# A change to a kernel

A Trainium2 kernel in raw Bass. Each change is traced through the code before it is run; then its result is given, and at the end why.

## The inputs

From the reference program:

~~~python
D_MODEL = 1024
BATCH = 1
SEQ = 1024
DEPTH = 2
HEAD_DIM = 64
Q_HEADS = 8
KV_HEADS = 2
GROUP = Q_HEADS // KV_HEADS
ATTN_WIDTH = Q_HEADS * HEAD_DIM
KV_WIDTH = KV_HEADS * HEAD_DIM
WINDOW = 128
BLOCK = 128
POOL_WIDTH = D_MODEL - ATTN_WIDTH
POOL_WINDOWS = (2, 4, 8, 16)
POOL_GROUPS = len(POOL_WINDOWS)
POOL_GC = POOL_WIDTH // POOL_GROUPS
EVEN_IN = ATTN_WIDTH + 2 * KV_WIDTH + ATTN_WIDTH + POOL_WIDTH + POOL_WIDTH
EVEN_MIX = ATTN_WIDTH + POOL_WIDTH
CONV_WIDTH = D_MODEL
CONV_K = 31
ODD_IN = 3 * CONV_WIDTH
EPS = 1e-6
NEG = -1e30
N_EVEN = (DEPTH + 1) // 2
N_ODD = DEPTH // 2
DEPTH_2 = 1
N_META = 16
D_MIX = D_MODEL
D_ATTN = D_MIX // 2
N_ATTN_HEADS = D_ATTN // HEAD_DIM
D_CONV = D_MIX - D_ATTN
N_CONV_GROUPS = D_CONV // HEAD_DIM
CONV_WIDTH_2 = 3
D_FF = 4 * D_MODEL
Q_BLOCK = 128
EPS_2 = 1e-5
NEG_INF = -1e30
D_IN_PROJ = 3 * D_ATTN + N_ATTN_HEADS + 3 * D_CONV
_drawn_inputs = setup_inputs
def setup_inputs(seed=0):
    out = dict(first_inputs(seed))
    for name, value in second_inputs(seed + 1).items():
        if name != "x":
            out[name + "_2"] = value
    return out
def setup_inputs(seed=0):
    import zlib
    import numpy as np
    out = dict(_drawn_inputs(seed))
    spreads = {}
    factors = {'a_sinks': 3.003,
     'c_ln_b': 3.596,
     'norm_mix_g_2': 3.249,
     'out_norm_g_2': 40.784,
     'norm_mlp_g_2': 12.432,
     'final_norm_g_2': 19.163}
    for name, (base, spread) in spreads.items():
        noise = np.random.default_rng([zlib.crc32(name.encode()), seed]).standard_normal(out[name].shape)
        drawn = base * np.exp(spread * noise) if base else spread * noise
        out[name] = __import__('jax').numpy.asarray(drawn.astype(out[name].dtype))
    for name, factor in factors.items():
        out[name] = (out[name] * factor).astype(out[name].dtype)
    return out
~~~

## The kernel

This version passes the check below. Parts that the changes do not touch are left out, as marked.

~~~python
from contextlib import ExitStack
import concourse.bass as bass
from concourse import mybir
ALU = mybir.AluOpType
ACT = mybir.ActivationFunctionType
AX = mybir.AxisListType
F32 = mybir.dt.float32
F32R = mybir.dt.float32r
BF16 = mybir.dt.bfloat16
I32 = mybir.dt.int32
P = 128
S = 1024
D = 1024
KD = D // P
# ... lines 15 to 24 left out
TAPS = 31
# ... lines 26 to 40 left out
OUT0, IN1, OUT1, IN2 = "out0", "in1", "out1", "in2"
# ... lines 42 to 46 left out
WORDER = [C_IN0 + n for n in ORDER0]
P_OUT0 = (len(WORDER), len(WORDER) + KD)
WORDER += 2 * list(range(C_OUT0, C_IN1))
P_IN1A = len(WORDER)
# ... lines 51 to 62 left out
P_IN2A = len(WORDER)
# ... lines 64 to 113 left out
JOBS += [(OUT1, k, 0) for k in range(KD)]
JOBS += [(N_G, g, 1) for g in range(KD)]
JOBS += [(IN2, c, 0) for c in range(8)]
JOBS += [(OUT1, k, 1) for k in range(KD)]
JOBS += [(IN2, c, 0) for c in range(17, 21)]
JOBS += [(IN2, c, 1) for c in (*range(8), *range(17, 21))]
JOB = {job: n for n, job in enumerate(JOBS)}
SUM_AT = [[P_IN1A + n for n in range(8, 16)] + [P_IN1B + n for n in (0, 1, 2, 3, 3, 4, 5, 6, 7, 8, 8, 9)]
          + [P_GATEA + n for n in range(8)] + [P_IN1C, P_IN1C + 1],
          [P_IN1C + n for n in range(3, 6)] + [P_OUT1A + n for n in (0, 1, 2, 2, 3, 4, 5, 5, 6, 7)]
          + [P_GATEB + n for n in (0, 1, 2, 2, 3, 4, 5, 5, 6, 7)] + [P_IN2A + n for n in (0, 1, 2, 2, 3, 4, 5)]]
assert [len(at) for at in SUM_AT] == [TAPS - 1, TAPS - 1]
MOVED = 1 + [p >= P_GATEB + 7 for p in SUM_AT[1]].index(True)
# ... lines 127 to 130 left out
USE_MLP = USE0 + 18 + len(REST) + KD
X_IN0, X_OUT0, X_IN1, X_OUT1, X_IN2, X_MLP = 0, (8, 16), (24, 32), (40, 56), (48, 64), 72
G_PRE0, G_POST0, G_PRE1, G_POST1, G_DWB, G_LNG, G_LNB, G_MIX, G_OUTN, G_MLP = range(10)
NGAIN = 10
NW = 3
N_PRE0, N_MLP = range(2)
H_POST0, H_PRE1, H_LN, H_POST1, H_MIX = range(5)
# ... lines 138 to 145 stand in the diff
        self.sem = sem
        self.n = 0
    def by(self, ins):
        self.n += 1
        ins.then_inc(self.sem, 1)
        return self.n
def pieces(lo, hi):
# ... lines 153 to 156 left out
def build(nc, x, meta, weights, gains, taps, pool_w, pool_scale, conv_w, b_f, sinks, final_g, out):
    with ExitStack() as ctx:
# ... lines 159 to 169 left out
        X = fixed("X", [P, KD, S])
# ... lines 171 to 216 left out
        G1 = at("G1", [P, KD, TAPS - 1 + S], area)
        YG = at("YG", [P, KD, S], area + 33728)
# ... lines 219 to 221 left out
        TAPW = at("TAPW", [P, KD, TAPS], area + 74688)
        ONES = at("ONES", [P, P], o_dist)
        XMT = G1[0:META, 1, TAPS - 1:]
# ... lines 225 to 303 left out
        PS = ctx.enter_context(nc.psum_tensor("PS", [P, 8 * HALF], F32))
# ... lines 305 to 312 left out
        def bank(b, n=1):
            return PS[:, b * HALF:(b + n) * HALF]
# ... lines 315 to 326 left out
        x_hi = sem("x_hi")
        x_split = sem("x_split")
# ... lines 329 to 355 left out
        h_added = [sem("sq_added_a"), sem("sq_added_b")]
# ... lines 357 to 361 left out
        h_scaled = [sem("x_scaled_a"), sem("x_scaled_b")]
# ... lines 363 to 478 left out
        def w_low(*which):
            return P_END + W_LOWS.index(which) + 1
        def x_high(*which):
            return X_MLP + HIGHS.index(which) + 1
        def x_low(*which):
            return X_MLP + LOWS.index(which) + 1
# ... lines 485 to 493 left out
        def made2(c, q):
            return len(PRODUCTS) + 7 * c + order_at(c).index(q) + 1
        def accumulated(c, q):
            return USE_MLP + 4 * c + next(i for i, qs in enumerate(paired_at(c)) if q in qs) + 1
        def acc(j, q):
            n = next(i for i, qs in enumerate(PAIRED) if q in qs)
            half = PAIRED[n].index(q)
# ... lines 501 to 530 left out
        def tokens(h):
            return slice(h * HALF, (h + 1) * HALF)
        def conv_out(h):
            return slice(0, HALF) if h == 0 else slice(TAPS - 1 + HALF, TAPS - 1 + S)
        def taps_of(h):
            return [*range(1, TAPS), 0] if h == 0 else list(range(TAPS))
# ... lines 537 to 541 left out
            n = JOB[job]
            eng.wait_ge(bank_free[n % 4], n // 4 + 1)
        def freed_by(ins, job):
            ins.then_inc(bank_free[JOB[job] % 4], 1)
        def tap_acc(q):
            return SSUMH[1] if q == 0 else SQH[:, 1, 0, :]
        def tap_buffer(h, i, q):
            moved = h == 1 and i >= MOVED
# ... lines 550 to 557 stand in the diff
            return bank((6, 4)[c % 2] if c < 8 else 6)[:, 0:LB]
        def slot_queries(eng, h):
            c, e = divmod(h, 2)
            own, other = slice(HD * e, HD * (e + 1)), slice(HD * (1 - e), HD * (2 - e))
            eng.wait_ge(kq_lo, 2 * c + 2)
            eng.dma_start(QQ[e][own, :].bitcast(F32), QH2[own, :].bitcast(F32)).then_inc(slot_in[e], 16)
            eng.dma_start(QQ[e][other, :].bitcast(F32), QH2[own, :].bitcast(F32)).then_inc(slot_in[e], 16)
# ... lines 565 to 567 left out
        def _(sp):
# ... lines 569 to 575 left out
            def keep_x(k):
                if k == 0:
                    sp.wait_ge(x_split, X_IN2[1] + KD)
                sp.dma_start(XD[:, k, :], X[:, k, :]).then_inc(x_kept, 16)
# ... lines 580 to 624 left out
            for p in range(1, P_IN2B + 6):
                load(p)
                if 6 <= p < 10:
                    sp.wait_ge(squared, KD)
                    sp.wait_ge(x_split, X_IN0 + KD)
                    sp.dma_start(XD0[:, 2 * p - 12:2 * p - 10, :], X[:, 2 * p - 12:2 * p - 10, :]).then_inc(x_kept, 16)
                k = p - P_OUT0[0] - 3
                if 0 <= k < KD:
# ... lines 633 to 635 left out
                    sp.dma_start(X[:, k, :], XD0[:, k, :]).then_inc(x_back, 16)
# ... lines 637 to 659 left out
            sp.dma_start(X[:, 0:4, :], XD[:, 0:4, :]).then_inc(x_back, 16)
            sp.dma_start(X[:, 4:8, :], XD[:, 4:8, :]).then_inc(x_back, 16)
# ... lines 662 to 684 left out
            sp.wait_ge(t_sum, SUMS.index((3, 3)) + 1)
# ... lines 686 to 697 left out
            def load_op(gr, r):
                if gr >= 1:
                    sp.wait_ge(a_hi, highs_done(TILES.index((gr - 1, r)), 0))
# ... lines 701 to 709 left out
            def load_h(m):
# ... lines 711 to 717 left out
                sp.dma_start(HT[t][:], HKEPT[:, 2 * j + e, tokens(half)]).then_inc(x_in[t], 16)
# ... lines 719 to 766 left out
        def _(pool):
# ... lines 768 to 830 left out
            def add_tap(h, i, q):
                pool.wait_ge(tap_product, 2 * TAPS * h + 2 * i + q + 1)
# ... lines 833 to 858 left out
            def sums(n):
# ... lines 860 to 862 left out
                if n == 1:
                    pool.wait_ge(x_kept, 16 * (4 + 2 * KD))
                    pool.wait_ge(t_sum, SUMS.index((3, 3)) + 1)
# ... lines 866 to 875 left out
            def low_sums(n):
                for i in range(2):
                    pool.wait_ge(ws_hi, 4 * n + 2 * i + 2)
                    two = slice(2 * i, 2 * i + 2)
# ... lines 880 to 940 left out
            def sums_v(i):
# ... lines 942 to 962 left out
                for h in range(2):
                    two = slice(2 * h, 2 * h + 2)
                    pool.wait_ge(ws_hi, 4 * NP + 2 * i + h + 1)
                    g.tensor_tensor(VSL[e][:, two], VS[e][:, two], VSH[e][:, two].bitcast(F32),
# ... lines 967 to 989 left out
        def _(pe):
# ... lines 991 to 1006 left out
            def chunk(p, x_ready, meta=False, hooks=None):
# ... lines 1008 to 1012 left out
                for k in range(KD):
                    for hook in (hooks or {}).get(k, ()):
                        hook()
                    pe.wait_ge(x_split, x_ready + k + 1)
# ... lines 1017 to 1025 left out
            def half_job(p, job, x_ready=None, hooks=()):
# ... lines 1027 to 1029 left out
                if n >= 4:
                    wait_freed(pe, JOBS[n - 4])
                for k in range(KD):
                    for at_k, hook in hooks:
                        if at_k == k:
                            hook()
                    if x_ready is not None:
                        pe.wait_ge(x_split, x_ready + k + 1)
# ... lines 1038 to 1044 stand in the diff
                if before is not None:
                    wait_freed(pe, before)
                parts = ((ring(job)[:, 0:LA], 0, LA), (beyond(job[1]), LA, LA + LB))
                for k in range(KD):
# ... lines 1049 to 1071 stand in the diff
            def norm_sum(n, ssum=SSUM):
                pe.wait_ge(consts, 7)
                pe.wait_ge(sq_added, (KD - 1) * (n + 1))
                for b in range(NB):
                    m = nc.tensor.matmul(bank(6)[0:8, 0:P], COLSEL[:, 7 - b:15 - b], ssum[:, b * P:(b + 1) * P],
                                         start=b == 0, stop=b == NB - 1, skip_group_check=True)
                m.then_inc(n_sum, 1)
# ... lines 1079 to 1084 left out
            def half_sum(h, e):
                pe.wait_ge(h_added[h], (KD - 1) * (e + 1))
                for b in range(4):
                    m = nc.tensor.matmul(bank(4 + h)[0:8, 0:P], COLSEL[:, 7 - b:15 - b], SSUMH[h][:, b * P:(b + 1) * P],
                                         start=b == 0, stop=b == 3, skip_group_check=True)
                m.then_inc(h_sum[h], 1)
            def half_wide(h, e):
                pe.wait_ge(h_inv[h], e + 1)
                for b in range(4):
                    m = nc.tensor.matmul(bank(4 + h)[:, b * P:(b + 1) * P], ROWSEL[:, b, :], RTH[h][:],
                                         start=True, stop=True, skip_group_check=True)
                m.then_inc(h_wide[h], 1)
            def block0():
# ... lines 1098 to 1105 left out
                def pool_mix(g):
                    if g == 0:
                        pe.wait_ge(evacuated, USE0 + 18)
                    elif g == 1:
                        pe.wait_ge(s0_max, UNITS0)
                    elif g == 2:
# ... lines 1112 to 1192 left out
            def mean1(h):
                for c in range(KD):
                    if c in SUM_GROUPS:
                        pe.wait_ge(group_ready, 2 * h + SUM_GROUPS.index(c) + 1)
                    else:
                        pe.wait_ge(cf_ready[h], CONV_GROUPS[h].index(6 if (h, c) == (1, 0) else c) + 1)
# ... lines 1199 to 1207 left out
            def out0():
# ... lines 1209 to 1211 left out
                for k in range(KD):
                    hooks = {0: ((4, lambda: half_sum(0, H_POST0)),), 4: ((5, lambda: half_sum(0, H_PRE1)),)}.get(k, ())
                    half_job(P_OUT0[1] + k, (OUT0, k, 1), X_OUT0[1] if k == 0 else None, hooks)
                    if k == 0:
                        half_wide(0, H_POST0)
                    if k == 4:
                        half_wide(0, H_PRE1)
            def in1():
                for i in range(2 * KD):
                    hooks = {0: ((4, lambda: half_sum(1, H_POST0)),),
                             4: ((5, lambda: half_sum(1, H_PRE1)),)}.get(i, ())
                    half_job(P_IN1A + i, ((N_B, N_A)[i % 2], GLU_ORDER[i // 2], 0), X_IN1[0] if i == 0 else None, hooks)
                    if i == 0:
                        half_wide(1, H_POST0)
                    if i == 4:
                        half_wide(1, H_PRE1)
                for i in range(10):
                    half_job(P_IN1B + i, ((N_B, N_A)[i % 2], GLU_ORDER[i // 2], 1), X_IN1[1] if i == 0 else None)
                for k in range(KD):
                    half_job(P_GATEA + k, (N_G, k, 0))
                mean1(0)
                for i in range(6):
                    hooks = {2: ((7, lambda: half_sum(0, H_LN)),), 3: ((5, lambda: half_wide(0, H_LN)),)}.get(i, ())
                    half_job(P_IN1C + i, ((N_A, N_B)[LAST_GLU[i][1]], LAST_GLU[i][0], 1), None, hooks)
            def out1_in2():
# ... lines 1237 to 1250 stand in the diff
                    half_job(P_OUT1B + k, (OUT1, k, 1), X_OUT1[1] if k == 0 else None)
                for c in range(4):
                    hooks = {0: ((6, lambda: half_sum(1, H_POST1)),), 3: ((KD + 1, lambda: half_sum(1, H_MIX)),)}.get(c, ())
                    key_job(P_KA + c, (IN2, 17 + c, 0), (IN2, 16 + c if c else 6, 0), hooks)
                    if c == 0:
                        half_wide(1, H_POST1)
                half_wide(1, H_MIX)
                for i, c in enumerate((*range(8), *range(17, 21))):
                    half_job(P_IN2B + i, (IN2, c, 1), X_IN2[1] if i == 0 else None)
# ... lines 1260 to 1394 left out
            def product(n, q):
# ... lines 1396 to 1404 left out
                elif q == 2:
                    if n < 2:
                        pe.wait_ge(evacuated, USE_MLP)
                    else:
                        pe.wait_ge(ff_copied, COPIES.index((n, 1)) + 1)
# ... lines 1410 to 1442 left out
                for k in range(4):
                    if n == 0:
                        if q == 1:
                            pe.wait_ge(x_split, x_low(0, k))
                        elif q == 2:
                            pe.wait_ge(x_split, x_low(0, 4 + k))
                        elif q == 5:
                            pe.wait_ge(x_split, x_low(1, k))
                        elif q in (4, 6, 7):
                            pe.wait_ge(x_split, x_low({6: 2, 7: 3, 4: 4}[q], k // 2))
# ... lines 1453 to 1467 left out
            def product_v(c, q):
# ... lines 1469 to 1471 left out
                if c % FG == 0:
                    pe.wait_ge(a_split, lows_done(TILES.index((gr, r))))
# ... lines 1474 to 1551 left out
        def _(act):
# ... lines 1553 to 1560 left out
            def half_hi(h, k, src):
                nc.scalar.activation(XH[:, k, tokens(h)], src, ACT.Copy).then_inc(x_hi, 1)
            def half_square(h, e, k, src):
                if k == 0 and e > 0:
                    act.wait_ge(h_added[h], (KD - 1) * e)
                if k >= 3:
                    act.wait_ge(h_added[h], (KD - 1) * e + k - 2)
                dst = bank(SQ_BANK[h, e]) if k == 0 else SQH[:, h, k % 2, :]
                nc.scalar.activation(dst, src, ACT.Square).then_inc(h_squared[h], 1)
            def half_root(h, e):
                act.wait_ge(h_sum[h], e + 1)
                nc.scalar.activation(RTH[h][:], bank(4 + h)[0:8, 0:P], ACT.Sqrt, scale=1.0 / D,
                                     bias=EPS[0:8, 1:2] if e == H_MIX else EPS[0:8, 0:1]).then_inc(h_root[h], 1)
# ... lines 1574 to 1584 left out
            for k in range(KD):
                hi(k, X[:, k, :], G_PRE0)
            for k in range(KD):
                square(N_PRE0, k, X[:, k, :])
# ... lines 1589 to 1619 left out
            for h in range(2):
                for k in range(KD):
# ... lines 1622 to 1628 left out
                    half_hi(h, k, P0[:, GA0 + k if k < 4 else GB0 + k - 4, tokens(h)])
            def half_out(h, stage, e, k):
                job = (stage, k, h)
                wait_full(act, job)
                half_square(h, e, k, ring(job))
                freed_by(nc.scalar.copy(YG[:, k, tokens(h)], ring(job)), job)
            def new_squares(h, e, ks):
                for k in ks:
                    act.wait_ge(h_new[h], KD * (e == H_MIX) + k + 1)
                    half_square(h, e, k, X[:, k, tokens(h)])
# ... lines 1639 to 1645 stand in the diff
                    h, n = divmod(made[0], 2 * TAPS)
                    i, q = divmod(n, 2)
                    if SUM_AT[h][max(i, 1) - 1] > p + 4 - h:
                        return
                    c, j = SUM_GROUPS[q], taps_of(h)[i]
                    tap, col = TAPW[:, c, j:j + 1], G1[:, c, h * HALF + j:(h + 1) * HALF + j]
                    if i == 0:
                        wait_freed(act, (N_A, c, h))
                        if h == 0:
                            act.wait_ge(taps_in, 16)
                            act.wait_ge(h_new[1], KD)
                            act.wait_ge(h_sum[1], H_PRE1 + 1)
                        else:
                            act.wait_ge(group_ready, q + 1)
                        nc.scalar.activation(tap_acc(q), col, ACT.Identity, scale=tap,
                                             bias=GAINS[:, G_DWB, c:c + 1]).then_inc(tap_product, 1)
                    else:
                        if h == 1 and i == MOVED:
                            act.wait_ge(h_new[0], KD + 4)
                        if i >= 3 and not (h == 1 and MOVED <= i < MOVED + 2):
                            act.wait_ge(tap_sum[q], summed_in(h, i - 2))
                        nc.scalar.activation(tap_buffer(h, i, q), col, ACT.Copy, scale=tap).then_inc(tap_product, 1)
                    made[0] += 1
            def sigmoid_b(h, i):
                job = (N_B, GLU_ORDER[i], h)
                wait_full(act, job)
                freed_by(nc.scalar.activation(G1[:, GLU_ORDER[i], TAPS - 1 + h * HALF:TAPS - 1 + (h + 1) * HALF], ring(job),
                                              ACT.Sigmoid), job)
            act.wait_ge(x_split, X_OUT0[1] + KD)
            for k in range(KD):
                half_out(0, OUT0, H_POST0, k)
# ... lines 1677 to 1690 left out
            half_root(0, H_POST0)
            half_out(1, OUT0, H_POST0, 0)
            half_out(1, OUT0, H_POST0, 1)
            new_squares(0, H_PRE1, range(4))
            half_out(1, OUT0, H_POST0, 2)
            new_squares(0, H_PRE1, range(4, KD))
            half_out(1, OUT0, H_POST0, 3)
            half_root(0, H_PRE1)
            half_out(1, OUT0, H_POST0, 4)
            scaled_hi(0, H_PRE1, range(4))
            half_out(1, OUT0, H_POST0, 5)
            scaled_hi(0, H_PRE1, range(4, KD))
            half_out(1, OUT0, H_POST0, 6)
            half_out(1, OUT0, H_POST0, 7)
            half_root(1, H_POST0)
            sigmoid_b(0, 0)
            new_squares(1, H_PRE1, range(4))
            sigmoid_b(0, 1)
# ... lines 1709 to 1714 stand in the diff
            tap_products(P_IN1A + 6)
            for i in range(4, KD):
                sigmoid_b(0, i)
                tap_products(P_IN1A + 2 * i)
            def silu_gate(h, g):
                job = (N_G, g, h)
                wait_full(act, job)
                freed_by(nc.scalar.activation(YG[:, g, tokens(h)], ring(job), ACT.Silu), job)
# ... lines 1723 to 1726 left out
            def gated_hi(h, between=()):
                for k in range(KD + 1):
                    if k >= 2:
                        act.wait_ge(y1_ready[h], k)
                        half_hi(h, k - 1, bank(GATED_BANKS[h][(k - 1) % 2]))
                    if k < KD:
                        act.wait_ge(cn_ready[h], k + 1)
                        if k >= 2:
                            act.wait_ge(x_split, X_OUT1[h] + k - 1)
                        nc.scalar.activation(bank(GATED_BANKS[h][k % 2]), G1[:, k, conv_out(h)], ACT.Silu,
                                             bias=GAINS[:, G_LNB, k:k + 1]).then_inc(cn_silu[h], 1)
                    if k == 1:
                        act.wait_ge(y1_ready[h], 1)
                        half_hi(h, 0, bank(GATED_BANKS[h][0]))
# ... lines 1741 to 1743 left out
            for i in range(5):
                sigmoid_b(1, i)
                tap_products(P_IN1B + 2 * i)
            act.wait_ge(x_split, X_IN1[1] + KD)
            for g in range(KD):
                silu_gate(0, g)
                tap_products(P_GATEA + g)
# ... lines 1751 to 1753 left out
            tap_products(P_IN1C)
            sigmoid_b(1, 6)
            tap_products(P_IN1C + 1)
            sigmoid_b(1, 7)
            half_root(0, H_LN)
            tap_products(P_IN1C + 2)
            gated_hi(0, ((1, lambda: tap_products(P_IN1C + 3)), (3, lambda: tap_products(P_IN1C + 4)),
                         (6, lambda: tap_products(P_IN1C + 5))))
            def gate_b(g):
# ... lines 1763 to 1765 left out
                tap_products(P_GATEB + g)
            for k in range(KD):
                half_out(0, OUT1, H_POST1, k)
                tap_products(P_OUT1A + k)
            half_root(0, H_POST1)
            gate_b(0)
            new_squares(0, H_MIX, range(4))
            gate_b(1)
            gate_b(2)
            new_squares(0, H_MIX, range(4, KD))
            gate_b(3)
            half_root(0, H_MIX)
            gate_b(4)
            scaled_hi(0, H_MIX, range(4))
            gate_b(5)
            scaled_hi(0, H_MIX, range(4, KD))
            gate_b(6)
            gate_b(7)
            tap_products(P_IN2A)
            def front_copy(c, dst):
                job = (IN2, c, 0)
                wait_full(act, job)
                nc.scalar.copy(dst[:, 0:LA], ring(job)[:, 0:LA])
                freed_by(nc.scalar.copy(dst[:, LA:LA + LB], beyond(c)), job)
            def back_copy(c, dst):
                job = (IN2, c, 1)
                wait_full(act, job)
                freed_by(nc.scalar.copy(dst[:, LA + LB:L], ring(job)), job)
# ... lines 1794 to 1853 left out
            def keys_hi(c):
# ... lines 1855 to 1858 left out
                else:
                    wait_freed(act, (IN2, 20, 1))
# ... lines 1861 to 1930 left out
            def gained_hi(k):
                act.wait_ge(t_sum, SUMS.index((1, k)) + 1)
                nc.scalar.activation(TH[1][:, k, :], TS[1][:, k, :], ACT.Copy).then_inc(x_hi, 1)
            for i, k in enumerate(OUT2):
                act.wait_ge(evacuated, USE[C_OUT2 + i] + 1)
                act.dma_start(HKEPT[:, k, :], X[:, k, :]).then_inc(x_kept, 16)
# ... lines 1937 to 1940 left out
                nc.scalar.activation(bank(4, 2) if i else RB[:], X[:, k, :], ACT.Square).then_inc(squared, 1)
                if k < 4:
                    act.wait_ge(x_split, x_low(0, k))
# ... lines 1944 to 1949 left out
            def sums_hi(i):
                for part in range(2):
                    act.wait_ge(t_sum, SUMS.index((i, 2 * part + 1)) + 1)
                    two = slice(2 * part, 2 * part + 2)
                    nc.scalar.activation(TH[i][:, two, :], TS[i][:, two, :], ACT.Copy).then_inc(x_hi, 1)
            def weights_hi(n):
                if n == 1:
                    act.wait_ge(x_split, x_low(0, KD - 1))
# ... lines 1958 to 1972 left out
            def square_kept(n, t):
# ... lines 1974 to 1976 left out
                if t != R12:
                    act.wait_ge(squared, KD * (N_MLP + 1) + SQUARED.index((n, t)) + 1)
# ... lines 1979 to 1995 left out
            def sums_v_hi(i):
                for h in range(2):
                    two = slice(2 * h, 2 * h + 2)
                    act.wait_ge(ff_sum, S_OUT + 4 * i + 2 * h + 2)
                    nc.scalar.activation(VSH[i % 2][:, two], VS[i % 2][:, two], ACT.Copy).then_inc(ws_hi, 1)
# ... lines 2001 to 2047 left out
        def _(dve):
            def then(ins):
                dve.wait_ge(step.sem, step.by(ins))
            def lo(x_ready, k, src, gain):
                dve.wait_ge(x_hi, x_ready + k + 1)
                v.scalar_tensor_tensor(out=XL[:, k, :], in0=src, scalar=GAINS[:, gain, k:k + 1], in1=XH[:, k, :].bitcast(F32),
                                       op0=ALU.mult, op1=ALU.subtract).then_inc(x_split, 1)
            def half_lo(h, x_ready, k, src):
                dve.wait_ge(x_hi, x_ready[h] + k + 1)
                v.tensor_tensor(XL[:, k, tokens(h)], src, XH[:, k, tokens(h)].bitcast(F32),
                                ALU.subtract).then_inc(x_split, 1)
            def half_add(h, e, k):
                dve.wait_ge(h_squared[h], KD * e + k + 1)
                if k >= 2:
                    dve.wait_ge(h_added[h], (KD - 1) * e + k - 1)
                so_far = bank(SQ_BANK[h, e])
                v.tensor_tensor(so_far if k < KD - 1 else SSUMH[h], so_far, SQH[:, h, k % 2, :],
                                ALU.add).then_inc(h_added[h], 1)
            def half_inverse(h, e):
                dve.wait_ge(h_root[h], e + 1)
                v.reciprocal(RTH[h][:], RTH[h][:]).then_inc(h_inv[h], 1)
# ... lines 2069 to 2087 left out
            for b in range(NB):
                dve.wait_ge(psum_full, b + 1)
                v.tensor_copy(X[:, :, b * P:(b + 1) * P], slot(b).rearrange("p (k t) -> p k t", k=KD)).then_inc(evacuated, 1)
# ... lines 2091 to 2191 left out
            for h in range(2):
                for k in range(KD):
# ... lines 2194 to 2197 left out
                    half_lo(h, X_OUT0, k, P0[:, GA0 + k if k < 4 else GB0 + k - 4, tokens(h)])
            then(v.memset(G1[:, :, 0:TAPS - 1], 0.0))
            then(v.memset(ONES[:], 1.0))
            def add_output(h, stage, e, gain, ks, beside=None):
                if stage == OUT0:
                    dve.wait_ge(x_back, 16 * KD)
                for k in ks:
                    if k == 0:
                        dve.wait_ge(h_wide[h], e + 1)
                    wait_freed(dve, (stage, k, h))
                    y, x_ = YG[:, k, tokens(h)], X[:, k, tokens(h)]
                    scaled = bank(ADD_BANK[h, e]) if (h, e) in ADD_BANK else y
                    if k >= 1:
                        dve.wait_ge(h_new[h], KD * (e == H_POST1) + k)
                    n = step.by(v.scalar_tensor_tensor(out=scaled, in0=y, scalar=GAINS[:, gain, k:k + 1],
                                                       in1=bank(4 + h), op0=ALU.mult, op1=ALU.mult))
                    if beside is not None:
                        beside(k)
                    dve.wait_ge(step.sem, n)
                    v.tensor_tensor(x_, x_, scaled, ALU.add).then_inc(h_new[h], 1)
                    if k >= 3:
                        half_add(h, e + 1, k - 2)
            def scaled_lo(h, e, x_ready, gain, ks):
                n = KD * (e == H_MIX)
                for k in ks:
                    if k == 0:
                        dve.wait_ge(h_wide[h], e + 1)
                        dve.wait_ge(h_new[h], n + KD)
# ... lines 2226 to 2236 stand in the diff
                wait_freed(dve, (N_B, g, h))
                dst = G1[:, g, TAPS - 1 + h * HALF:TAPS - 1 + (h + 1) * HALF]
                freed_by(v.tensor_tensor(dst, ring((N_A, g, h)), dst, ALU.mult), (N_A, g, h))
            summed, closed = {}, {}
            def tap(h, g, i, b):
                j = taps_of(h)[i]
                src, weight = G1[:, g, h * HALF + j:(h + 1) * HALF + j], TAPW[:, g, j:j + 1]
                if i == 0:
                    wait_freed(dve, (N_A, g, h))
                    dve.wait_ge(x_split, X_IN1[1] + KD)
                    if b in closed:
                        dve.wait_ge(*closed[b])
                    ins = v.tensor_scalar(bank(b), src, weight, GAINS[:, G_DWB, g:g + 1], ALU.mult, ALU.add)
                else:
                    was, n = summed[h, g]
                    dve.wait_ge(step.sem, n)
                    last = i == TAPS - 1
                    ins = v.scalar_tensor_tensor(out=src if last else bank(b), in0=src, scalar=weight, in1=bank(was),
                                                 op0=ALU.mult, op1=ALU.add)
                if i < TAPS - 1:
                    summed[h, g] = b, step.by(ins)
                else:
                    ins.then_inc(cf_ready[h], 1)
                    closed[b] = (cf_ready[h], CONV_GROUPS[h].index(g) + 1)
            def conv(h, g, first, end):
                for i in range(first, end):
                    tap(h, g, i, 7)
            def pair(h, g, g2, later, glus):
                for i in range(TAPS + later):
                    if i in glus:
                        glu(*glus[i])
                    if i < TAPS:
                        tap(h, g, i, 7)
                    if i >= later:
                        tap(h, g2, i - later, 6)
            def split(h, g):
                sums, n = (7, 6), {}
                for i in range(TAPS - 1):
# ... lines 2275 to 2284 left out
                j = taps_of(h)[TAPS - 1]
# ... lines 2286 to 2290 left out
                closed[7] = closed[6] = (cf_ready[h], CONV_GROUPS[h].index(g) + 1)
            def mids(h, between=None):
                dve.wait_ge(mu_sum, h + 1)
                for k in range(KD):
                    if k == 6 and between is not None:
# ... lines 2296 to 2299 left out
                    if k >= 2:
                        half_add(h, H_LN, k - 1)
                half_add(h, H_LN, KD - 1)
            def normed(h, between=()):
                dve.wait_ge(h_wide[h], H_LN + 1)
                dve.wait_ge(cf_mid[h], KD)
                for k in range(KD + 2):
# ... lines 2307 to 2310 left out
                    if 1 <= k <= KD:
# ... lines 2312 to 2314 left out
                        v.tensor_tensor(y, y, YG[:, k - 1, tokens(h)], ALU.mult).then_inc(y1_ready[h], 1)
                    if k >= 2:
                        dve.wait_ge(y1_ready[h], k - 1)
                        half_lo(h, X_OUT1, k - 2, bank(GATED_BANKS[h][(k - 2) % 2]))
# ... lines 2319 to 2321 left out
            for k in range(1, KD):
                half_add(0, H_POST0, k)
# ... lines 2324 to 2336 left out
            half_inverse(0, H_POST0)
            add_output(0, OUT0, H_POST0, G_POST0, range(4))
            half_add(1, H_POST0, 1)
            add_output(0, OUT0, H_POST0, G_POST0, range(4, KD))
            half_add(0, H_PRE1, 6)
            half_add(0, H_PRE1, 7)
            half_add(1, H_POST0, 2)
            half_inverse(0, H_PRE1)
            half_add(1, H_POST0, 3)
            half_add(1, H_POST0, 4)
            scaled_lo(0, H_PRE1, X_IN1, G_PRE1, range(5))
            half_add(1, H_POST0, 5)
            scaled_lo(0, H_PRE1, X_IN1, G_PRE1, range(5, KD + 1))
            half_add(1, H_POST0, 6)
            half_add(1, H_POST0, 7)
            half_inverse(1, H_POST0)
            dve.wait_ge(taps_in, 16)
            add_output(1, OUT0, H_POST0, G_POST0, range(4))
            glu(0, 0)
            add_output(1, OUT0, H_POST0, G_POST0, range(4, KD))
            half_add(1, H_PRE1, 6)
            half_add(1, H_PRE1, 7)
            glu(0, 1)
            half_inverse(1, H_PRE1)
            scaled_lo(1, H_PRE1, X_IN1, G_PRE1, range(4))
            glu(0, 2)
            scaled_lo(1, H_PRE1, X_IN1, G_PRE1, range(4, KD + 1))
            pair(0, 0, 1, 3, {2: (0, 3), 8: (0, 4), 17: (0, 5), 26: (0, 6), 33: (0, 7)})
            pair(0, 2, 3, 0, {9: (1, 0), 18: (1, 1), 28: (1, 2)})
            pair(0, 6, 7, 0, {4: (1, 3), 13: (1, 4)})
            split(1, 0)
            conv(1, 1, 0, 3)
            mids(0)
            conv(1, 1, 3, 8)
# ... lines 2371 to 2410 stand in the diff
                wait_full(dve, job)
# ... lines 2412 to 2424 stand in the diff
            normed(1, ((5, lambda: front_product(3)),))
            for k in range(1, KD):
                half_add(1, H_POST1, k)
            half_inverse(1, H_POST1)
            add_output(1, OUT1, H_POST1, G_POST1, range(KD))
            half_add(1, H_MIX, 6)
            half_add(1, H_MIX, 7)
            half_inverse(1, H_MIX)
            wait_freed(dve, (IN2, 20, 0))
            scaled_lo(1, H_MIX, X_IN2, G_MIX, range(KD + 1))
            def take_long(c, dst, add=None):
# ... lines 2436 to 2438 left out
                if add is None:
# ... lines 2440 to 2445 left out
            for c in range(4):
                job = (IN2, 2 * c + 1, 1)
                wait_full(dve, job)
                wait_freed(dve, (IN2, 2 * c, 1))
                freed_by(v.tensor_tensor(CU[:, c, LA + LB:L], ring(job), CU[:, c, LA + LB:L], ALU.mult), job)
            for c in range(4):
                t = T2[0][:, 0:S]
                if c == 0:
                    wait_freed(dve, (IN2, 7, 1))
# ... lines 2455 to 2479 left out
            for c in range(4):
# ... lines 2481 to 2483 left out
                elif c == 1:
                    dve.wait_ge(cum_kept, 32)
                elif c >= 2:
# ... lines 2487 to 2496 left out
            def max_part(h, i):
                dve.wait_ge(m2_full, NB * h + i + 1)
                w = min(META + P * (i + 1), S)
                if i == 0:
                    if h >= 1:
                        dve.wait_ge(m2_turned, h)
                    then(v.tensor_reduce(SMALL[:, 28:29], bank(6)[:, w:w + META], AX.X, ALU.max))
                v.tensor_reduce(SMALL[:, 20 + i:21 + i], bank(max_bank(h, i), 2)[:, 0:w], AX.X, ALU.max).then_inc(m2_part, 1)
# ... lines 2505 to 2597 left out
            def gained(k):
                dve.wait_ge(x_gained, k + 1)
                v.tensor_tensor(TS[1][:, k, :], X[:, k, HALF:], X[:, k, 0:HALF], ALU.subtract).then_inc(t_sum, 1)
            def gained_lo(k):
                dve.wait_ge(x_hi, x_high(1, k))
                v.tensor_tensor(TL[1][:, k, :], TS[1][:, k, :], TH[1][:, k, :].bitcast(F32),
                                ALU.subtract).then_inc(x_split, 1)
            def operand_lo(k):
# ... lines 2606 to 2608 left out
                v.scalar_tensor_tensor(out=dst, in0=src, scalar=GAINS[:, G_MLP, k:k + 1], in1=high.bitcast(F32),
                                       op0=ALU.mult, op1=ALU.subtract).then_inc(x_split, 1)
            def third(k):
                v.scalar_tensor_tensor(out=TS[3][:, k, :], in0=X[:, k + 4, HALF:], scalar=GAINS[:, G_MLP, k + 4:k + 5],
                                       in1=X[:, k, HALF:], op0=ALU.mult, op1=ALU.subtract).then_inc(t_sum, 1)
            def second(k):
                dve.wait_ge(t_sum, SUMS.index((3, k)) + 1)
                v.tensor_tensor(TS[2][:, k, :], TS[3][:, k, :], X[:, k, 0:HALF], ALU.add).then_inc(t_sum, 1)
            def fourth(k):
                dve.wait_ge(t_sum, SUMS.index((2, k)) + 1)
                dve.wait_ge(x_split, x_low(0, k + 4))
# ... lines 2620 to 2628 left out
            def sums_lo(i):
                for part in range(2):
                    two = slice(2 * part, 2 * part + 2)
                    dve.wait_ge(x_hi, x_high(i, part))
                    dve.wait_ge(t_sum, len(SUMS) if i != 3 else SUMS.index((2, 3)) + 1)
                    v.tensor_tensor(TL[i][:, two, :], TS[i][:, two, :], TH[i][:, two, :].bitcast(F32),
                                    ALU.subtract).then_inc(x_split, 1)
            for i, k in enumerate(OUT2):
# ... lines 2637 to 2640 left out
                v.tensor_tensor(X[:, k, :], X[:, k, :], slot(use), ALU.add).then_inc(evacuated, 1)
# ... lines 2642 to 2664 left out
            def take_product(n, t):
# ... lines 2666 to 2671 left out
                if t == U2:
                    made(6)
                    dve.wait_ge(ff_copied, COPIES.index((n, 1)) + 1)
# ... lines 2675 to 2685 left out
                elif t == C11:
                    dve.wait_ge(ff_copied, COPIES.index((n, 2)) + 1)
# ... lines 2688 to 2709 left out
            def sums_out(n):
                r11, r12, r21, r22 = (rows_of(n, q) for q in range(4))
                dve.wait_ge(squared, KD * (N_MLP + 1) + SQUARED.index((n, R12)) + 1)
# ... lines 2713 to 2869 left out
~~~

## The check

Each version is built for the chip and then run in the instruction-level simulator with its race detector on. The run must end, and the outputs must be finite and agree with the reference within bounds. A version can fail by a data race, a semaphore race, a deadlock, NaN or inf, wrong values, a read of memory that it has not written, or a refusal by the build. The simulator fills memory that was never written with NaN and refuses most reads of bytes that still belong to an earlier tile.

## Change 1, to the kernel above

~~~diff
--- before.py
+++ after.py
@@ -138,8 +138,8 @@
 LA = LB = 264
 SQ_BANK = {(0, H_POST0): 6, (0, H_PRE1): 6, (0, H_LN): 6, (0, H_POST1): 5, (0, H_MIX): 5,
            (1, H_POST0): 5, (1, H_PRE1): 6, (1, H_LN): 7, (1, H_POST1): 7, (1, H_MIX): 7}
-ADD_BANK = {(0, H_POST0): 7, (1, H_POST0): 7, (1, H_POST1): 4}
-SCALED_BANKS = {(0, H_PRE1): (6, 7), (1, H_PRE1): (6, 7), (1, H_MIX): (6, 7)}
+ADD_BANK = {(0, H_POST0): 7, (1, H_POST0): 7, (0, H_POST1): 6, (1, H_POST1): 4}
+SCALED_BANKS = {(0, H_PRE1): (6, 7), (1, H_PRE1): (6, 7), (0, H_MIX): (5, 6), (1, H_MIX): (6, 7)}
 GATED_BANKS = ((5, 6), (6, 7))
 class Signal:
     def __init__(self, sem):
@@ -550,8 +550,6 @@
             return YG[:, 2 * q + i % 2 + (0 if moved else 4), tokens(0 if moved else 1)]
         def summed_in(h, i):
             return (TAPS - 2) * h + i
-        def scaled_to(h, e, k):
-            return YG[:, 6 + k % 2, tokens(0)] if (h, e) == (0, H_MIX) else bank(SCALED_BANKS[h, e][k % 2])
         def max_bank(h, i):
             return 4 if h < 2 and i % 2 == 1 else 6
         def beyond(c):
@@ -1038,7 +1036,7 @@
                     m = three(ring(job), WH[:, u, k * P:(k + 1) * P], WL[:, u, k * P:(k + 1) * P],
                               XH[:, k, tokens(h)], XL[:, k, tokens(h)], k == 0, k == KD - 1, ((0, HALF),))
                 m.then_inc(half_full, 1)
-            def front_job(p, job, before, x_ready=None, hooks=()):
+            def front_job(p, job, before, hooks=()):
                 u = p % NW
                 pe.wait_ge(w_ready, p + 1)
                 wait_freed(pe, JOBS[JOB[job] - 4])
@@ -1049,23 +1047,23 @@
                     for at_k, hook in hooks:
                         if at_k == k:
                             hook()
-                    if x_ready is not None:
-                        pe.wait_ge(x_split, x_ready + k + 1)
                     for dst, a, b in parts:
                         m = three(dst, WH[:, u, k * P:(k + 1) * P], WL[:, u, k * P:(k + 1) * P],
                                   XHM[:, k, a:b], XLM[:, k, a:b], k == 0, k == KD - 1, ((0, b - a),))
                 m.then_inc(half_full, 1)
-            def key_job(p, job, before, hooks=()):
+            def key_job(p, job, before, hooks=(), x_ready=None):
                 u = p % NW
                 pe.wait_ge(w_ready, p + 1)
                 wait_freed(pe, JOBS[JOB[job] - 4])
                 for dst, a, b in ((ring(job)[:, 0:LA], 0, LA), (beyond(job[1]), LA, LA + LB)):
-                    if a == LA:
+                    if a == LA and before is not None:
                         wait_freed(pe, before)
                     for k in range(KD):
                         for at_k, hook in hooks:
                             if at_k == k + (KD if a else 0):
                                 hook()
+                        if x_ready is not None:
+                            pe.wait_ge(x_split, x_ready + k + 1)
                         m = three(dst, WH[:, u, k * P:(k + 1) * P], WL[:, u, k * P:(k + 1) * P],
                                   XHM[:, k, a:b], XLM[:, k, a:b], k == 0, k == KD - 1, ((0, b - a),))
                 m.then_inc(half_full, 1)
@@ -1237,14 +1235,16 @@
                 for k in range(KD):
                     half_job(P_OUT1A + k, (OUT1, k, 0), X_OUT1[0] if k == 0 else None)
                 for k in range(KD):
-                    hooks = {0: ((6, lambda: half_sum(0, H_POST1)),), 1: ((2, lambda: half_wide(0, H_POST1)),),
-                             5: ((0, lambda: half_sum(0, H_MIX)), (6, lambda: half_wide(0, H_MIX)))}.get(k, ())
+                    hooks = {0: ((4, lambda: half_sum(0, H_POST1)),), 1: ((1, lambda: half_wide(0, H_POST1)),),
+                             5: ((1, lambda: half_sum(0, H_MIX)), (5, lambda: half_wide(0, H_MIX)))}.get(k, ())
                     half_job(P_GATEB + k, (N_G, k, 1), None, hooks)
                 pe.wait_ge(m_split, 1)
                 for c in range(8):
                     hooks = ((1, lambda: half_sum(1, H_LN)), (5, lambda: half_wide(1, H_LN))) if c == 7 else ()
-                    front_job(P_IN2A + c, (IN2, c, 0), (IN2, c - 2, 0) if c >= 2 else None,
-                              X_IN2[0] if c == 0 else None, hooks)
+                    if c == 0:
+                        key_job(P_IN2A, (IN2, 0, 0), None, (), X_IN2[0])
+                    else:
+                        front_job(P_IN2A + c, (IN2, c, 0), (IN2, c - 2, 0) if c >= 2 else None, hooks)
                     if c == 4:
                         mean1(1)
                 for k in range(KD):
@@ -1639,7 +1639,7 @@
             def scaled_hi(h, e, ks):
                 for k in ks:
                     act.wait_ge(h_scaled[h], KD * (e == H_MIX) + k + 1)
-                    half_hi(h, k, scaled_to(h, e, k))
+                    half_hi(h, k, bank(SCALED_BANKS[h, e][k % 2]))
             made = [0]
             def tap_products(p):
                 while made[0] < 4 * TAPS:
@@ -1709,6 +1709,7 @@
             new_squares(1, H_PRE1, range(4, KD))
             half_root(1, H_PRE1)
             sigmoid_b(0, 2)
+            tap_products(P_IN1A + 4)
             scaled_hi(1, H_PRE1, range(4))
             sigmoid_b(0, 3)
             scaled_hi(1, H_PRE1, range(4, KD))
@@ -2226,11 +2227,11 @@
                     if k < KD:
                         if k >= 2:
                             dve.wait_ge(x_split, x_ready[h] + k - 1)
-                        v.scalar_tensor_tensor(out=scaled_to(h, e, k), in0=X[:, k, tokens(h)],
+                        v.scalar_tensor_tensor(out=bank(SCALED_BANKS[h, e][k % 2]), in0=X[:, k, tokens(h)],
                                                scalar=GAINS[:, gain, k:k + 1], in1=bank(4 + h), op0=ALU.mult,
                                                op1=ALU.mult).then_inc(h_scaled[h], 1)
                     if k >= 1:
-                        half_lo(h, x_ready, k - 1, scaled_to(h, e, k - 1))
+                        half_lo(h, x_ready, k - 1, bank(SCALED_BANKS[h, e][(k - 1) % 2]))
             def glu(h, i):
                 g = GLU_ORDER[i]
                 wait_full(dve, (N_A, g, h))
@@ -2371,40 +2372,28 @@
             half_inverse(0, H_LN)
             conv(1, 1, 8, 10)
             normed(0, ((2, lambda: glu(1, 5)), (5, lambda: glu(1, 6))))
-            def two(n):
-                if n < 21:
-                    tap(1, 1, 10 + n, 7)
-                elif n < 21 + TAPS:
-                    tap(1, 3, n - 21, 7)
+            dve.wait_ge(x_split, X_OUT1[0] + KD)
+            added = (7, 11, 14, 18, 22, 26, 30)
+            for i in range(TAPS):
+                if i == 4:
+                    glu(1, 7)
+                if i in added:
+                    half_add(0, H_POST1, 1 + added.index(i))
+                if i < 21:
+                    tap(1, 1, 10 + i, 7)
                 else:
-                    tap(1, 7, n - 21 - TAPS, 7)
-                if n < TAPS:
-                    tap(1, 2, n, 6)
-                else:
-                    tap(1, 6, n - TAPS, 6)
-            dve.wait_ge(x_split, X_OUT1[0] + KD)
-            added = (11, 15, 19, 22, 26, 30, 34)
-            for n in range(38):
-                if n == 4:
-                    glu(1, 7)
-                if n in added:
-                    half_add(0, H_POST1, 1 + added.index(n))
-                if n == 37:
-                    half_inverse(0, H_POST1)
-                two(n)
-            add_output(0, OUT1, H_POST1, G_POST1, range(KD), lambda k: tap(1, 3, 17 + k, 7))
+                    tap(1, 3, i - 21, 7)
+                tap(1, 2, i, 6)
+            conv(1, 3, 10, 11)
+            half_inverse(0, H_POST1)
+            conv(1, 3, 11, 13)
+            add_output(0, OUT1, H_POST1, G_POST1, range(KD), lambda k: tap(1, 3, 13 + k, 7))
             half_add(0, H_MIX, 6)
-            tap(1, 6, 7, 6)
+            conv(1, 3, 21, 22)
             half_add(0, H_MIX, 7)
-            for i in range(3):
-                tap(1, 3, 25 + i, 7)
-                if i == 0:
-                    dve.wait_ge(h_added[0], (KD - 1) * (H_MIX + 1))
-                tap(1, 6, 8 + i, 5)
+            conv(1, 3, 22, 25)
             half_inverse(0, H_MIX)
-            for i in range(3):
-                tap(1, 3, 28 + i, 7)
-                tap(1, 6, 11 + i, 5)
+            conv(1, 3, 25, 27)
             scaled_lo(0, H_MIX, X_IN2, G_MIX, range(KD + 1))
             def front_product(c):
                 job = (IN2, 2 * c + 1, 0)
@@ -2412,13 +2401,17 @@
                 wait_freed(dve, (IN2, 2 * c, 0))
                 v.tensor_tensor(CU[:, c, 0:LA], ring(job)[:, 0:LA], CU[:, c, 0:LA], ALU.mult)
                 freed_by(v.tensor_tensor(CU[:, c, LA:LA + LB], beyond(2 * c + 1), CU[:, c, LA:LA + LB], ALU.mult), job)
-            for i in range(TAPS):
-                if i == 12:
-                    front_product(0)
-                tap(1, 7, i, 7)
-                if i < 17:
-                    tap(1, 6, 14 + i, 5)
-            front_product(1)
+            for i in range(TAPS + 4):
+                if i in (12, 22):
+                    front_product((12, 22).index(i))
+                if i < 4:
+                    tap(1, 3, 27 + i, 7)
+                else:
+                    tap(1, 7, i - 4, 7)
+                if i == 0:
+                    dve.wait_ge(x_split, X_IN2[0] + KD)
+                if i < TAPS:
+                    tap(1, 6, i, 5)
             mids(1, lambda: front_product(2))
             half_inverse(1, H_LN)
             wait_freed(dve, (IN2, 6, 0))
~~~

### Trace

1. Hunks in the diff's order.
 - Tables: `ADD_BANK` gains `(0, H_POST1): 6`; `SCALED_BANKS` gains `(0, H_MIX): (5, 6)`.
 - `scaled_to` is removed; `scaled_hi` and `scaled_lo` index `SCALED_BANKS` directly, so YG planes 6 and 7 of half 0 are no longer scratch.
 - `front_job` loses `x_ready`; `key_job` gains it and accepts `before=None`.
 - `out1_in2`: hooks move by a few k, and job (IN2, 0, 0) runs through `key_job`.
 - ACT: an extra `tap_products(P_IN1A + 4)`.
 - DVE: the tap schedule for half 1 (groups 1, 2, 3, 6, 7; banks 5, 6, 7) is rewritten; a wait on `x_split` replaces one on `h_added`; `front_product(1)` moves inside the loop.

2. Bank 6 as scratch in `add_output(0, OUT1, H_POST1)`: who used it before? `normed(0)` used gated banks 5 and 6, and `dve.wait_ge(x_split, X_OUT1[0] + KD)` (48) stands before the loop. Then `tap(1, 2, i, 6)` runs i = 0..30 entirely within the loop. Its last tap reads bank 6, writes G1 and increments `cf_ready`.
 Can the k = 0 write of bank 6 overtake that read? After it come `conv(1, 3, 10, 11)`, `half_inverse(0, H_POST1)` and `conv(1, 3, 11, 13)`. Tap 11 waits on the step count of tap 10, which was issued later than tap(1, 2, 30). The Trainium skill's PSUM page states the VectorE queue is strict FIFO. Further, `add_output` waits on `h_wide`, which follows a reciprocal issued after that read. The ordering holds.

3. Bank 6 within `add_output`. At k = 0 the product goes to bank 6 and the step wait precedes the add. At k = 1 `dve.wait_ge(h_new[h], 8 + 1)` covers the previous add's read; at k = 7 the count is 15. Operands: `in0=y` in SBUF, `in1=bank(4)` in PSUM, then `x_` in SBUF with bank 6. One PSUM tensor input each, which the PSUM page allows; fp32 output is legal. The tap beside it is in bank 7 and the squares are in bank 5, so no bank is shared with ACT.

4. Banks 5 and 6 in `scaled_lo(0, H_MIX)`. Bank 5 held the running square sum. The preceding `half_inverse(0, H_MIX)` waits on `h_root`, which needs `h_sum`, which needs `h_added[0]` at 35. That covers the last `half_add`, so removing the explicit `h_added` wait costs nothing here.
 Bank 6: k = 0 waits for `h_new[0]` at 8 + 8 = 16, covering the last add.
 At k = 2 bank 5 is rewritten after `x_split` reaches 49. `half_lo(0)` has then finished, and it had waited on `x_hi`, so ACT's read is also over. At k = 7 the count is 54. ACT reads bank k % 2 only after `h_scaled`, while DVE's next write is in the other bank. No collision between the two engines.

5. Is PE kept out of bank 6 meanwhile? `beyond(0)` is bank 6, and the former `front_job` would have written it at k = 0. `key_job` writes only `ring(job)[:, 0:LA]` for k = 0..7, waiting `x_split >= 48 + k + 1`. At k = 7 it has seen 56, so every `half_lo` is done before the `a == LA` pass starts writing bank 6. The x_split waits in that second pass are already met. Both passes still accumulate k = 0..7 into separate banks.
 Job 1's `beyond(1)` is bank 4, read by `scaled_lo`; PE has already seen 56 there too. Later calls give `front_job` its hooks as the fourth positional argument, matching the new signature.

6. Bank 5 for group 6. At loop i = 0, `dve.wait_ge(x_split, X_IN2[0] + KD)` stands before `tap(1, 6, 0, 5)`, so ACT and DVE reads of bank 5 are closed.
 PE's later uses of bank 5, `half_sum(1, H_LN)` at c = 7 among them, come after `mean1(1)`'s c = 0 wait, which is for group 6's `cf_ready`. They follow completion of group 6's taps.

7. Do the taps remain complete? Group 1: 10..30 at i = 0..20. Group 3: 0..9 at i = 21..30, then 10, 11–12, 13–20 beside, 21, 22–24, 25–26, 27–30. Group 2: 0..30. Group 6: 0..30. Group 7: 0..30 at i = 4..34. None is missing or doubled.
 The `cf_ready[1]` order was 0, 1, 2, 3, 6, 7. Now 3 ends at i = 3, 6 at i = 30 and 7 at i = 34: the same order, so the hidden `CONV_GROUPS` indices still match. Bank 7 starts group 7 at i = 4 with the `closed[7]` wait on group 3.

8. Can the moved hooks deadlock? PE at GATEB 1, k = 1 waits for `h_inv`; DVE's path to it needs glu and OUT1A work, issued earlier by PE, and ACT's `half_root(0, H_POST1)` precedes `gate_b(0)`.
 PE at GATEB 5, k = 1 waits for the MIX sums; ACT needs gates 0..2 for the squares, already computed by PE. The wide at k = 5 needs `half_root(0, H_MIX)` after `gate_b(3)`, also already computed.

9. `front_product(1)` at i = 22 now precedes group 6's end at i = 30, and `mean1(1)` waits for that end. The product needs job 3 full and job 2 freed. Job 3 comes before `mean1(1)` and needs job 1 freed by `front_product(0)` at i = 12. No cycle appears. Groups 6 and 7 end before `mids(1)` as before.

10. `tap_products(P_IN1A + 4)`: the limit is P_IN1A + 8 for h = 0, so products i = 0 and i = 1 are made for both q; i = 2 needs P_IN1A + 9 and returns. Its i = 0 waits on glu of the sum groups. Would that glu come after `scaled_lo(1, H_PRE1, range(4))`, which needs ACT's later `scaled_hi`? Then ACT and DVE would hang.
 `GLU_ORDER` and `SUM_GROUPS` are left out. The DVE convolves 0, 1, 2, 3, 6, 7, so the sum groups are 4 and 5. Group 0 is tapped before `glu(0, 3)`, while group 1 waits until just after it, which fits 4 and 5 at positions 0 and 1. `glu(0, 0)` and `glu(0, 1)` both precede `half_inverse(1, H_PRE1)`. This is likely but not printed.
 Its buffers: SSUMH[1] and SQH half 1 are released through `h_sum[1]` at 2, already awaited by `half_root(1, H_PRE1)`; YG half 1 by `h_new[1]` at 8.

11. Moved tap buffers, YG planes 0..3 of half 0: MOVED = 23, first produced at `gate_b(4)`, after `h_new[0] >= 12`. Reads of y for k = 0..3 are over by then. Planes 6 and 7 lose a user, which removes a hazard.

12. Weighing: no fault was found in the printed lines. The riskiest new access is DVE's bank 6 scratch against PE's `beyond(0)`, closed by `pe.wait_ge(x_split, x_ready + k + 1)` in the first pass of `key_job`. The remaining doubt is the unprinted glu order behind the earlier `tap_products`, which would show as a hang. The forecast is a pass.

Verdict before the run: it passes the check (chance of passing: 83 in 100).

### Result

The version passed the check.

## Why change 1 passed

A near version failed with a data race:

~~~text
PsumBankConflict: PSUM bank conflict (core 0): PE WRITE(PS) and the earlier Activation READ(PS) both use PSUM bank 6, partitions 0-31, and nothing orders them: the earlier instruction is Activation instruction #432 and engine PE is only synchronized with Activation instructions through #428.
Prior Instruction I-14895 : ACT Activation wait:S[x_scaled_a]>=16 out=[dt.float32r@XHM_50_set+7296:[[8320, 128], [1, 512]]] in=[dt.float32@PS_set+3072:[[4096, 128], [1, 512]], 0, 1, 0] func=ActivationFunctionType.Copy  update:S[x_hi]++1
[cut]
~~~

From that version to this one:

~~~diff
--- before.py
+++ after.py
@@ -1037,5 +1037,5 @@
                               XH[:, k, tokens(h)], XL[:, k, tokens(h)], k == 0, k == KD - 1, ((0, HALF),))
                 m.then_inc(half_full, 1)
-            def front_job(p, job, before, x_ready=None, hooks=()):
+            def front_job(p, job, before, hooks=()):
                 u = p % NW
                 pe.wait_ge(w_ready, p + 1)
@@ -1048,16 +1048,14 @@
                         if at_k == k:
                             hook()
-                    if x_ready is not None:
-                        pe.wait_ge(x_split, x_ready + k + 1)
                     for dst, a, b in parts:
                         m = three(dst, WH[:, u, k * P:(k + 1) * P], WL[:, u, k * P:(k + 1) * P],
                                   XHM[:, k, a:b], XLM[:, k, a:b], k == 0, k == KD - 1, ((0, b - a),))
                 m.then_inc(half_full, 1)
-            def key_job(p, job, before, hooks=()):
+            def key_job(p, job, before, hooks=(), x_ready=None):
                 u = p % NW
                 pe.wait_ge(w_ready, p + 1)
                 wait_freed(pe, JOBS[JOB[job] - 4])
                 for dst, a, b in ((ring(job)[:, 0:LA], 0, LA), (beyond(job[1]), LA, LA + LB)):
-                    if a == LA:
+                    if a == LA and before is not None:
                         wait_freed(pe, before)
                     for k in range(KD):
@@ -1065,4 +1063,6 @@
                             if at_k == k + (KD if a else 0):
                                 hook()
+                        if x_ready is not None:
+                            pe.wait_ge(x_split, x_ready + k + 1)
                         m = three(dst, WH[:, u, k * P:(k + 1) * P], WL[:, u, k * P:(k + 1) * P],
                                   XHM[:, k, a:b], XLM[:, k, a:b], k == 0, k == KD - 1, ((0, b - a),))
@@ -1242,6 +1242,8 @@
                 for c in range(8):
                     hooks = ((1, lambda: half_sum(1, H_LN)), (5, lambda: half_wide(1, H_LN))) if c == 7 else ()
-                    front_job(P_IN2A + c, (IN2, c, 0), (IN2, c - 2, 0) if c >= 2 else None,
-                              X_IN2[0] if c == 0 else None, hooks)
+                    if c == 0:
+                        key_job(P_IN2A, (IN2, 0, 0), None, (), X_IN2[0])
+                    else:
+                        front_job(P_IN2A + c, (IN2, c, 0), (IN2, c - 2, 0) if c >= 2 else None, hooks)
                     if c == 4:
                         mean1(1)
~~~

The tightest new place is bank 6. `SCALED_BANKS` entry `(0, H_MIX): (5, 6)` puts odd-k scaled tiles there, and `beyond(0)` is also `bank((6, 4)[c % 2] ...)`, bank 6.

For job (IN2, 0, 0) this version calls `key_job`. Its first pass writes only `ring(job)[:, 0:LA]`, and `pe.wait_ge(x_split, x_ready + k + 1)` climbs from 49 to 56. Every `half_lo` of that half is then done, and each had waited on `x_hi`, so ACT's reads are over before the second pass writes bank 6.

The near version used `front_job`, whose k = 0 trip writes both parts after only `x_split >= 49`. The message fits: the ACT read has `wait:S[x_scaled_a]>=16`, which is 8 + k + 1 with k = 7, and `PS_set+3072`, which is 6 × 512. PE was synchronized only through ACT #428, and the read was #432. The message is cut before the PE instruction; it is likely a matmul into `beyond(0)`.

The kernel before the change was safe with `front_job` because `scaled_to` kept these tiles in `YG`. The rule, no unordered accesses by two engines to one bank and quadrant, is in the message and the Trainium skill's PSUM page, which says the hardware does not arbitrate.

The trace in hindsight. Step 5 decided it, and step 12 names the same line; step 5's 48 and 56, and step 4's 49 and 54, recount correctly.

Two false wordings. Step 3's "so no bank is shared with ACT" is too wide: ACT's `half_square` writes the k = 0 square to bank 5 and ACT's `half_root` reads bank 4; `h_squared` and the chain from `h_root` to `h_wide` order them, and only banks 6 and 7 are free of ACT there. Step 11, "which removes a hazard", is the other. The moved taps use planes 0..3, the old scratch used planes 6 and 7 after `h_new[0]` reached 16, and the earlier kernel passed; the printed lines show no hazard there.

The other figures hold: 35 in step 4, the tap ranges in step 7, the P_IN1A + 8 limit in step 10, MOVED = 23.

Step 10 guessed the glu order, since `GLU_ORDER` and `SUM_GROUPS` are left out; step 7 leaned on the unprinted `CONV_GROUPS`. The pass settles both for the simulator: no hang and no wrong index. A chip run: not run.

To carry over. When scratch moves into a PSUM bank that a later matmul also targets, check that the matmul's first write to that bank waits for the last reader, not merely for its own k-th operand. A per-k wait protects the bank only if that bank's writes start after the wait for the last k whose tile lies in it, here k = 7.
